# A change to a kernel

A Trainium2 kernel in raw Bass. Each change is traced through the code before it is run; then its result is given, and at the end why.

## The inputs

From the reference program:

~~~python
D_MODEL = 2048
BATCH = 1
SEQ = 256
DEPTH = 1
NUM_MIXERS = 2
N_GLA_LAYERS = (DEPTH + NUM_MIXERS - 1) // NUM_MIXERS
N_GDN_LAYERS = DEPTH // NUM_MIXERS
EPS = 1e-6
CHUNK = 64
PLE_DIM = 256
D_FF = ((8 * D_MODEL + 3 * 256 - 1) // (3 * 256)) * 256
GLA_HEADS = 4
GLA_DK = D_MODEL // (2 * GLA_HEADS)
GLA_DV = D_MODEL // GLA_HEADS
GLA_KEY_DIM = GLA_HEADS * GLA_DK
GLA_VAL_DIM = GLA_HEADS * GLA_DV
GLA_GATE_RANK = 16
GLA_GATE_NORM = 16.0
GLA_PROJ = 2 * GLA_KEY_DIM + 2 * GLA_VAL_DIM + 2 * GLA_GATE_RANK
GDN_QK_HEADS = D_MODEL // 128
GDN_V_HEADS = 2 * GDN_QK_HEADS
GDN_DK = 128
GDN_DV = 128
GDN_KEY_DIM = GDN_QK_HEADS * GDN_DK
GDN_VAL_DIM = GDN_V_HEADS * GDN_DV
GDN_CONV_DIM = 2 * GDN_KEY_DIM + GDN_VAL_DIM
CONV_W = 5
GDN_PROJ = GDN_CONV_DIM + GDN_VAL_DIM + 4 * GDN_V_HEADS
HEAD_DIM = 64
A_HEADS = 8
A_WIDTH = A_HEADS * HEAD_DIM
CHUNK_2 = 128
B_WIDTH = 768
CONV_WIDTH = 3
DILATION_PATTERNS = ((128, 1), (512, 4), (2048, 16))
D_FF_2 = 4 * D_MODEL
def setup_inputs(seed=0):
    out = dict(first_inputs(seed))
    for name, value in second_inputs(seed + 1).items():
        if name != "x":
            out[name + "_2"] = value
    return out
def setup_inputs(seed=0):
    import zlib
    import numpy as np
    out = dict(_drawn_inputs(seed))
    spreads = {}
    factors = {'ple_norm': 5.79,
     'attn_norm_2': 2.733,
     'q_norm_2': 44.828,
     'k_norm_2': 42.734,
     'mlp_norm_2': 11.393,
     'sgu_b_2': 4.743}
    for name, (base, spread) in spreads.items():
        noise = np.random.default_rng([zlib.crc32(name.encode()), seed]).standard_normal(out[name].shape)
        drawn = base * np.exp(spread * noise) if base else spread * noise
        out[name] = __import__('jax').numpy.asarray(drawn.astype(out[name].dtype))
    for name, factor in factors.items():
        out[name] = (out[name] * factor).astype(out[name].dtype)
    return out
~~~

## The kernel

This version passes the check below. Parts that the changes do not touch are left out, as marked.

~~~python
import numpy as np
import concourse.bass as bass
from concourse import mybir
from contextlib import ExitStack
F32 = mybir.dt.float32
F32R = mybir.dt.float32r
U32 = mybir.dt.uint32
ALU = mybir.AluOpType
ACT = mybir.ActivationFunctionType
AX = mybir.AxisListType
P = 128
T = 256
D = 2048
DT = D // P
EPS = 1e-6
RING = 8
KP = DT // 2
GLA_H = 4
GLA_U = 8
DV_T = 4
LEVELS = [1, 2, 4, 8, 16, 32, 64, 128]
FFN_HALVES = [24, 20]
MLP_HALF = 32
HD = 64
C_H = 12
# ... lines 26 to 31 stand in the diff
        self.name, self.k, self.groups, self.u = name, k, groups, u
        self.kp = k // 2
        self.slot0, self.group0 = slot0, group0
        self.iters = groups // u
# ... lines 36 to 44 left out
    for name, k, groups, u in order:
# ... lines 46 to 50 left out
STAGES, N_SLOTS = plan()
def build(nc, A, out):
    st = STAGES
    with ExitStack() as ctx:
        def sb(name, shape, dt=F32, where=ctx):
            return where.enter_context(nc.sbuf_tensor(name, shape, dt))
        def sem(name):
            return ctx.enter_context(nc.semaphore(name))
        raw = sb("raw", [P, RING, 2, T])
# ... lines 60 to 66 stand in the diff
        gain_fa = sb("gain_fa", [P, DT, 1])
        half = sb("half", [P, 2, T])
        total = sb("total", [P, 2, T])
        scaled = sb("scaled", [P, 2, T])
# ... lines 71 to 74 left out
        rs = sb("rs", [P, T])
        rs_final = sb("rs_final", [P, T])
        causal = sb("causal", [P, P])
        head_pair = sb("head_pair", [P, 2])
        qk_gain = sb("qk_gain", [P, 2])
        conv_w = sb("conv_w", [P, 6, 3])
        small = sb("small", [P, 6, 48])
        with ExitStack() as gla:
# ... lines 83 to 89 left out
            b_gate = sb("b_gate", [P, 2, GLA_U], where=gla)
            out_gain = sb("out_gain", [P, DV_T], where=gla)
        with ExitStack() as main:
# ... lines 93 to 100 stand in the diff
            lr_t = sb("lr_t", [P, T], where=early)
        with ExitStack() as ple:
            sb("pad_p", [P, 16 * T], where=ple)
            p_split = sb("p_split", [P, 2, 2, T], F32R, where=ple)
            p_raw = sb("p_raw", [P, 2, T], where=ple)
            rh_wide = sb("rh_wide", [P, 2 * GLA_H, P], where=ple)
# ... lines 107 to 123 stand in the diff
        lo_ready = sem("lo_ready")
        slots_used = sem("slots_used")
        half_ready = sem("half_ready")
        sum_done = sem("sum_done")
        evict_done = sem("evict_done")
        x_hi_ready = sem("x_hi_ready")
        tile_ready = sem("tile_ready")
        silu_done = sem("silu_done")
        prod_done = sem("prod_done")
# ... lines 133 to 136 left out
        norm_ms = sem("norm_ms")
        norm_root = sem("norm_root")
# ... lines 139 to 145 left out
        late_consts = sem("late_consts")
# ... lines 147 to 173 left out
        qk_sq = sem("qk_sq")
        hs_done = sem("hs_done")
        hs_ready = sem("hs_ready")
        rb_done = sem("rb_done")
        qn_ready = sem("qn_ready")
        sc_done = sem("sc_done")
        sc_read = sem("sc_read")
        nm_ready = sem("nm_ready")
        e_ready = sem("e_ready")
        ln_ready = sem("ln_ready")
        lm_ready = sem("lm_ready")
        wexp = sem("wexp")
        pw_ready = sem("pw_ready")
# ... lines 187 to 198 stand in the diff
            if not isinstance(n, int) or n > 0:
                eng.wait_ge(s, n)
        def first_time(it):
            return isinstance(it, int) and it == 0
        def iterate(eng, n, body):
            body(0)
            if n > 1:
                with eng.Fori(1, n) as it:
                    body(it)
        tiles_before = {"qk": 16}
        n = 16
# ... lines 210 to 220 stand in the diff
                for c in range(RING // 2):
                    wait(sp, lo_ready, RING * (t - 1) + 2 * c + 2)
                    sp.dma_start(raw[:, 2 * c:2 * c + 2], A["stream"][RING // 2 * t + c]).then_inc(raw_loaded[c], 16)
            sp.dma_start(ones[:], A["ones"]).then_inc(ones_loaded, 16)
            turn(0)
            for dst, src in ((ident, "ident"), (w_up, "w_up"), (b_gate, "b_gate"), (out_gain, "out_gain"), (masks, "masks"),
                             (causal, "causal"), (head_pair, "head_pair"), (qk_gain, "qk_gain"), (conv_w, "conv_w")):
                sp.dma_start(dst[:], A[src]).then_inc(consts, 16)
            with sp.Fori(1, N_SLOTS // RING) as t:
                turn(t)
            e0 = 2 * st["mlp_out1"].group0
            for j in range(DT):
# ... lines 233 to 238 stand in the diff
            return causal[:].rearrange("p (a i) -> p a i", a=1).broadcast_to([P, 8, P])
        @block.tensor
        def _(pe):
            def slot(n, r, kp, moving, banks, first, last):
                pe.wait_ge(lo_ready, n + 1)
                for a in range(2):
                    x = moving(2 * kp + a)
                    for b, bank in enumerate(banks):
# ... lines 247 to 249 left out
                        mm = pe.matmul(ps[:, bank, 0:T], w_lo[:, r, a, w], x[:, 0],
                                       start=False, stop=last and a == 1, skip_group_check=True)
                mm.then_inc(slots_used, 1)
            def groups(s, it, moving, needs=(), after_first=None, after=None):
# ... lines 254 to 267 left out
            def stage(name, moving, needs=(), after_first=None):
                iterate(pe, st[name].iters, lambda it: groups(st[name], it, moving, needs, after_first))
            def norm(k, cols):
                def go():
                    pe.wait_ge(sq_added, k)
                    for c in range(cols):
                        mm = pe.matmul(ps[:, 4, c * T:(c + 1) * T], ones[:], sq_sum[:, c], start=True, stop=True,
                                       skip_group_check=True)
                    mm.then_inc(norm_sum, 1)
                return go
# ... lines 278 to 356 left out
            for hd in range(GLA_H):
                for tt in range(2):
                    for d in range(DV_T):
                        n = hd * DV_T + d
                        mm = pe.matmul(ps[:, 6, tt * GLA_H + hd:tt * GLA_H + hd + 1],
# ... lines 362 to 366 left out
            for hd in range(GLA_H):
                for tt in range(2):
                    mm = pe.matmul(ps[:, 4 + hd // 2, (hd % 2) * T + tt * P:(hd % 2) * T + (tt + 1) * P],
# ... lines 370 to 372 left out
            tb = tiles_before
            stage("gla_out", lambda k: acts[:, k], [(2 * hd, tile_ready, tb["gla_out"] - 12 + 4 * hd) for hd in range(GLA_H)])
            stage("ffn_in0", lambda k: xs[:, k],
                  [(0, tile_ready, tb["ffn_in0"] - 2), (KP - 1, tile_ready, tb["ffn_in0"])], norm(16, 1))
            for n in range(2):
                s = st[f"ffn_out{n}"]
                if n:
                    stage("ffn_in1", lambda k: xs[:, k])
# ... lines 381 to 448 stand in the diff
                s = st[f"mlp_out{n}"]
                if n:
                    stage("mlp_in1", lambda k: xs[:, k])
# ... lines 452 to 461 left out
        def slots_body(s, it, split, finish, before, extra=None):
            for u in range(s.u):
                for kp in range(s.kp):
                    local = u * s.kp + kp
                    split(s.slot0 + it * s.body_slots + local, local % RING,
                          s.slot0 // RING + it * (s.body_slots // RING) + local // RING)
                    if 4 <= kp < 8:
                        if u > 0:
                            finish(s, it, u - 1, kp - 4)
                        elif not first_time(it):
                            finish(s, it - 1, s.u - 1, kp - 4)
                        elif before is not None:
                            finish(before, before.iters - 1, before.u - 1, kp - 4)
                    if extra is not None:
                        extra(u, kp)
        def slots_loop(eng, s, split, finish, before, extra=None):
            iterate(eng, s.iters, lambda it: slots_body(s, it, split, finish, before, extra if first_time(it) else None))
        @block.scalar
        def _(act):
            def split(n, r, turn):
# ... lines 482 to 485 left out
            def second(s, it, u, b):
# ... lines 487 to 491 left out
                elif kind:
                    act.wait_ge(prod_done, prods[s.name] + j + 1)
                    act.wait_ge(consts, 16 * N_CONST)
                    act.activation(acts[:, j, 0], prod[:, b], ACT.Copy).then_inc(x_hi_ready, 1)
                elif s.name in residual:
                    added, gain = residual[s.name]
                    act.wait_ge(evict_done, e + 1)
                    wait(act, sq_added, added + j - 1)
# ... lines 500 to 505 stand in the diff
            def third(s, it, u, b):
                if s.name == "ple_gate":
                    j = tile_of(s, it, u, b)
                    act.wait_ge(h_done, j + 1)
                    wait(act, sq_added, 32 + j - 1)
# ... lines 511 to 518 left out
            def finish(s, it, u, step):
                if step < 2:
                    halves(s, it, u, step)
                if 1 <= step < 3:
                    second(s, it, u, step - 1)
                if step == 3:
                    third(s, it, u, 0)
                    third(s, it, u, 1)
            def square_root(n):
                act.wait_ge(norm_ms, n)
                act.activation(root[:], ms[:], ACT.Sqrt).then_inc(norm_root, 1)
# ... lines 530 to 537 stand in the diff
            act.wait_ge(gains_loaded, 16)
            for c in range(4):
                act.wait_ge(x_loaded[c], 16)
                for j in range(4 * c, 4 * c + 4):
                    act.activation(xs[:, j, 0], h[:, j], ACT.Copy, scale=gains[:, 0, j]).then_inc(x_hi_ready, 1)
# ... lines 543 to 603 left out
            def y_hi(u, kp):
                if u == 0 and kp < GLA_H:
# ... lines 606 to 609 left out
                    act.activation(acts[:, tiles, 0], y[:, tiles], ACT.Copy).then_inc(x_hi_ready, 4)
                if (u, kp) == (0, 0):
                    ple_halves(7)
            stage("gla_out", None, y_hi)
            stage("ffn_in0", "gla_out", lambda u, kp: square_root(3) if (u, kp) == (1, 1) else None)
            stage("ffn_out0", "ffn_in0")
# ... lines 616 to 655 stand in the diff
            stage("mlp_out1", "mlp_in1")
            for step in range(2):
                finish(st["mlp_out1"], st["mlp_out1"].iters - 1, 1, step)
# ... lines 659 to 684 left out
        def _(dve):
            steps = [0]
            def link(ins):
                steps[0] += 1
                ins.then_inc(dve_step, 1)
                dve.wait_ge(dve_step, steps[0])
            def split(n, r, turn):
# ... lines 692 to 701 left out
            def first(s, it, u, b):
                e, j, name = add_halves(s, it, u, b), tile_of(s, it, u, b), s.name
                if name == "v":
                    wait(dve, vt_done, j // 2)
                    dve.tensor_tensor(scaled[:, b], total[:, b], rs[:], ALU.mult).then_inc(evict_done, 1)
                elif name in targets:
# ... lines 708 to 713 stand in the diff
                    dve.tensor_tensor(scaled[:, b], total[:, b], rs[:], ALU.mult).then_inc(evict_done, 1)
                elif hidden.get(name) == "swiglu":
                    dve.tensor_tensor(gate[:, b], total[:, b], rs[:], ALU.mult).then_inc(evict_done, 1)
                    dve.wait_ge(evict_done, e + 1)
                    dve.wait_ge(silu_done, prods[name] + j + 1)
                    wait(dve, tile_ready, tiles_in(name) + j - 1)
# ... lines 720 to 735 left out
            def tiles_in(name):
                return tiles_before[name]
            def then(s, it, u, b):
# ... lines 739 to 742 left out
                if kind:
                    dve.wait_ge(x_hi_ready, tiles_in(s.name) + j + 1)
                    dve.tensor_tensor(acts[:, j, 1], prod[:, b], acts[:, j, 0].bitcast(F32), ALU.subtract)\
                        .then_inc(tile_ready, 1)
                elif s.name in residual:
# ... lines 748 to 753 stand in the diff
                    dve.tensor_tensor(prod[:, b], act_gate[:, b], ple_val[:, j], ALU.mult).then_inc(prod_done, 1)
                    dve.wait_ge(prod_done, 44 + j + 1)
                    dve.tensor_tensor(h[:, j], h[:, j], prod[:, b], ALU.add).then_inc(h_done, 1)
# ... lines 757 to 763 left out
            def finish(s, it, u, step):
                if step < 2:
                    first(s, it, u, step)
                else:
                    then(s, it, u, step - 2)
                if step == 3:
                    last(s, it, u, 0)
                    last(s, it, u, 1)
            def stage(name, before, extra=None):
                slots_loop(dve, st[name], split, finish, st[before] if before else None, extra)
            def newton(out_, r, x, tmp):
                link(dve.reciprocal(out_, r))
                link(dve.tensor_tensor(tmp, out_, out_, ALU.mult))
                link(dve.tensor_tensor(tmp, tmp, x, ALU.mult))
                link(dve.tensor_scalar(tmp, tmp, -0.5, 1.5, ALU.mult, ALU.add))
                link(dve.tensor_tensor(out_, out_, tmp, ALU.mult))
# ... lines 780 to 949 left out
            def two_norms(u, kp):
                if (u, kp) == (1, 0):
                    norm_begin(5)
                if (u, kp) == (1, 2):
                    norm_end(5, rs_final[:])
                    link(dve.tensor_tensor(ms[:], rs_final[:], rs_final[:], ALU.mult))
                    link(dve.tensor_tensor(ms[:], ms[:], ps[:, 4, T:2 * T], ALU.mult))
                    dve.tensor_scalar(ms[:], ms[:], 1.0 / D, EPS, ALU.mult, ALU.add).then_inc(norm_ms, 1)
# ... lines 958 to 1052 stand in the diff
            stage("mlp_out1", "mlp_in1")
            for step in range(2):
                finish(st["mlp_out1"], st["mlp_out1"].iters - 1, 1, step)
def _slots(w):
    k, n = w.shape
    return w.reshape(k // 256, 2, P, n // T, T).transpose(3, 0, 2, 1, 4).reshape(-1, P, 2, T)
# ... lines 1059 to 1062 left out
def lay_out(inputs):
# ... lines 1064 to 1069 left out
    parts = [_slots(lr), _slots(w_in[:, 0:6144]), _slots(g["ple_w_proj"][0]), _slots(g["gla_w_out"][0])]
# ... lines 1071 to 1074 left out
        parts += [_slots(pair.reshape(D, k * T)), _slots(g["ffn_w_out"][0][cols])]
        at += k * P
    parts += [_slots(g["ple_w_gate"][0])]
# ... lines 1078 to 1084 stand in the diff
    stream = np.concatenate(parts)
    assert len(stream) == N_SLOTS
    stream = np.ascontiguousarray(stream.reshape(N_SLOTS // 2, 2, P, 2, T).transpose(0, 2, 1, 3, 4))
# ... lines 1088 to 1096 left out
    amask = np.stack([np.where(m, 0.0, NEG) for m in ok], 1).astype(f)
# ... lines 1098 to 1112 left out
        "qk_gain": np.stack([np.tile(g["q_norm_2"][0], 2), np.tile(g["k_norm_2"][0], 2)], 1),
# ... lines 1114 to 1130 left out
~~~

## The check

Each version is built for the chip and then run in the instruction-level simulator with its race detector on. The run must end, and the outputs must be finite and agree with the reference within bounds. A version can fail by a data race, a semaphore race, a deadlock, NaN or inf, wrong values, a read of memory that it has not written, or a refusal by the build. The simulator fills memory that was never written with NaN and refuses most reads of bytes that still belong to an earlier tile.

## Change 1, to the kernel above

~~~diff
--- before.py
+++ after.py
@@ -26,6 +26,7 @@
 N_IN2 = 44
 Q0, K0, V0, AV0, AU0, BC0, BX0, BB0 = 0, 6, 12, 18, 22, 26, 32, 38
 NEG = -1.0e38
+OUT2_ORDER = [0, 1, 2, 3, 10, 11, 12, 13, 4, 5, 6, 7, 14, 15, 8, 9]
 GAINS = ["mixer", "ffn", "ple", "final", "attn2", "mlp2"]
 class Stage:
     def __init__(self, name, k, groups, u, slot0, group0):
@@ -60,7 +61,17 @@
         w_hi = sb("w_hi", [P, RING, 2, T], F32R)
         w_lo = sb("w_lo", [P, RING, 2, T], F32R)
         h = sb("h", [P, DT, T])
-        xs = sb("xs", [P, DT, 2, T], F32R)
+        with ExitStack() as place:
+            xs = sb("xs", [P, DT, 2, T], F32R, where=place)
+        with ExitStack() as place:
+            prob = sb("prob", [P, C_H, 2, T], where=place)
+            amask = sb("amask", [P, 3, 2, T], where=place)
+            bias_a = sb("bias_a", [P, 4, P], where=place)
+        with ExitStack() as place:
+            sq_qk = sb("sq_qk", [P, 12, T], where=place)
+        with ExitStack() as place:
+            r_wide = sb("r_wide", [P, 2, 24, HD], where=place)
+        sb("xs_place", [P, 2 * DT * T])
         ones = sb("ones", [P, P])
         ident = sb("ident", [P, P])
         gains = sb("gains", [P, len(GAINS), DT, 1])
@@ -93,8 +104,8 @@
             acts = sb("acts", [P, MLP_HALF, 2, T], F32R, where=main)
             gate = sb("gate", [P, 2, T], where=main)
             act_gate = sb("act_gate", [P, 2, T], where=main)
+            sq = sb("sq", [P, 2, 2, T], where=main)
             prod = sb("prod", [P, 2, T], where=main)
-            sq = sb("sq", [P, 2, 2, T], where=main)
         with ExitStack() as early:
             sb("pad_early", [P, 64 * T], where=early)
             w_up = sb("w_up", [32, 2, GLA_U, P], where=early)
@@ -107,17 +118,12 @@
             sb("pad_ple", [P, 22 * T], where=ple)
             ple_val = sb("ple_val", [P, DT, T], where=ple)
         with ExitStack() as att:
-            prob = sb("prob", [P, C_H, 2, T], where=att)
-            amask = sb("amask", [P, 3, 2, T], where=att)
-            bias_a = sb("bias_a", [P, 4, P], where=att)
-            proj = sb("proj", [P, N_IN2, T], where=att)
+            sb("pad_in2", [P, 2 * DT * T], where=att)
+            proj = sb("proj", [P, BB0, T], where=att)
+            sb("pad_prod", [P, 4 * T], where=att)
             v2_nat = sb("v2_nat", [P, 2, 1280], where=att)
             prob_t = sb("prob_t", [P, 2, 2, T], where=att)
             sgu_wt = sb("sgu_wt", [P, 8, P], where=att)
-        with ExitStack() as over:
-            sq_qk = sb("sq_qk", [P, 12, T], where=over)
-        with ExitStack() as over:
-            r_wide = sb("r_wide", [P, 2, 24, HD], where=over)
         ps = ctx.enter_context(nc.psum_tensor("ps", [P, 8, 512], F32))
         raw_loaded = [sem(f"raw_loaded{i}") for i in range(RING // 2)]
         hi_ready = sem("hi_ready")
@@ -187,12 +193,17 @@
         pt_done = sem("pt_done")
         pt_read = sem("pt_read")
         yc_done = sem("yc_done")
+        yc_hi = sem("yc_hi")
+        yc_lo = sem("yc_lo")
         v2_done = sem("v2_done")
         v2_read = sem("v2_read")
         wm_ready = sem("wm_ready")
         ya_done = sem("ya_done")
+        ya_sum = sem("ya_sum")
         ya_ready = sem("ya_ready")
-        yb_ready = sem("yb_ready")
+        ya_hi = sem("ya_hi")
+        ya_lo = sem("ya_lo")
+        conv_step = sem("conv_step")
         N_CONST = 9
         block = ctx.enter_context(nc.Block())
         def wait(eng, s, n):
@@ -210,11 +221,12 @@
         for name in ("v", "og"):
             tiles_before[name] = n
         for name, made_before in (("gla_out", 16), ("ffn_in0", 16), ("ffn_out0", 24), ("ffn_in1", 0), ("ffn_out1", 20),
-                                  ("ple_gate", 16), ("in2", 16), ("out2", 16), ("mlp_in0", 16),
+                                  ("ple_gate", 16), ("in2", 16), ("out2", 6), ("mlp_in0", 16),
                                   ("mlp_out0", 32), ("mlp_in1", 0), ("mlp_out1", 32)):
             n += made_before
             tiles_before[name] = n
-        prods = {"ffn_in0": 0, "ffn_in1": 24, "mlp_in0": 60, "mlp_in1": 92}
+        prods = {"ffn_in0": 0, "ffn_in1": 24, "mlp_in0": 66, "mlp_in1": 98}
+        conv_prods = 60
         @block.sync
         def _(sp):
             def turn(t):
@@ -233,6 +245,14 @@
                 sp.wait_ge(evict_done, e0 + j + 1)
                 sp.dma_start(out[:, j], h[:, j]).then_inc(out_stored, 16)
             sp.wait_ge(out_stored, 16 * DT)
+        def through_in2(eng, body):
+            body(0)
+            with eng.Fori(1, 3) as it:
+                body(it)
+            for it in range(3, st["in2"].iters):
+                body(it)
+        def in2_group(s, it, u):
+            return it * s.u + u if s.name == "in2" and isinstance(it, int) else -1
         def y_tile(k):
             return 22 + k if k < 10 else 6 + k
         def causal3():
@@ -381,68 +401,87 @@
                 stage(s.name, lambda k: acts[:, k],
                       [(0, tile_ready, tb[s.name] - 2), (s.kp - 1, tile_ready, tb[s.name])])
             stage("ple_gate", lambda k: xs[:, k], [(0, tile_ready, tb["ple_gate"] - 2), (KP - 1, tile_ready, tb["ple_gate"])], norm(32, 1))
-            stage("in2", lambda k: acts[:, k],
-                  [(0, tile_ready, tb["in2"] - 2), (KP - 1, tile_ready, tb["in2"])], norm(48, 2))
-            pe.wait_ge(qk_sq, 1)
-            for tt in range(2):
-                for j in range(12):
-                    mm = pe.matmul(ps[:, 4, tt * 24 + 2 * j:tt * 24 + 2 * j + 2], sq_qk[:, j, tt * P:(tt + 1) * P],
-                                   head_pair[:], start=True, stop=True, skip_group_check=True)
-            mm.then_inc(hs_done, 1)
-            for n in range(5):
-                wait(pe, v2_read, n - 2)
-                for c in range(4):
-                    j, tt = (4 * n + c) % 10, (4 * n + c) // 10
-                    mm = pe.transpose(ps[:, 5 + n % 3, c * P:(c + 1) * P], proj[:, V0 + j, tt * P:(tt + 1) * P], ident[:])
-                mm.then_inc(v2_done, 1)
-            pe.wait_ge(hs_ready, 1)
-            pe.wait_ge(v2_read, 5)
-            for n in range(6):
-                wait(pe, qn_ready, 2 * (n - 3))
+            def head_squares():
+                pe.wait_ge(qk_sq, 2)
+                for tt in range(2):
+                    for j in range(12):
+                        mm = pe.matmul(ps[:, 4, tt * 24 + 2 * j:tt * 24 + 2 * j + 2], sq_qk[:, j, tt * P:(tt + 1) * P],
+                                       head_pair[:], start=True, stop=True, skip_group_check=True)
+                mm.then_inc(hs_done, 1)
+            def head_rstd(n):
+                wait(pe, qn_ready, 2 * (n - 2))
                 for c in range(2):
-                    j = 2 * n + c
                     for tt in range(2):
-                        r = r_wide[:, tt, 2 * j:2 * j + 2].rearrange("p a b -> p (a b)")
-                        mm = pe.matmul(ps[:, 4 + n % 4, c * T + tt * P:c * T + (tt + 1) * P],
-                                       r, ident[:],
+                        r = r_wide[:, tt, 4 * n + 2 * c:4 * n + 2 * c + 2].rearrange("p a b -> p (a b)")
+                        mm = pe.matmul(ps[:, 4 + n % 3, c * T + tt * P:c * T + (tt + 1) * P], r, ident[:],
                                        start=True, stop=True, skip_group_check=True)
                 mm.then_inc(rb_done, 1)
-            pe.wait_ge(qn_ready, 12)
-            for hd in range(C_H):
-                wait(pe, sc_read, 2 * (hd - 3))
+            def turn_v2(n):
+                pe.wait_ge(evict_done, 2 * st["in2"].group0 + V0 + 2 * n + 2)
+                wait(pe, v2_read, n)
+                for tt in range(2):
+                    for b in range(2):
+                        mm = pe.transpose(ps[:, 7, (2 * tt + b) * P:(2 * tt + b + 1) * P],
+                                          proj[:, V0 + 2 * n + b, tt * P:(tt + 1) * P], ident[:])
+                mm.then_inc(v2_done, 1)
+            def head_scores(hd):
+                pe.wait_ge(qn_ready, 12)
+                wait(pe, sc_read, 2 * (hd - 2))
                 j, rows = hd // 2, slice(HD * (hd % 2), HD * (hd % 2) + HD)
                 for tt in range(2):
-                    mm = pe.matmul(ps[:, 4 + hd % 4, tt * T:(tt + 1) * T], proj[rows, Q0 + j, tt * P:(tt + 1) * P],
+                    mm = pe.matmul(ps[:, 4 + hd % 3, tt * T:(tt + 1) * T], proj[rows, Q0 + j, tt * P:(tt + 1) * P],
                                    proj[rows, K0 + j], start=True, stop=True, skip_group_check=True)
                 mm.then_inc(sc_done, 1)
-            pe.wait_ge(wm_ready, 1)
-            pe.wait_ge(sum_done, 2 * st["out2"].group0)
-            for n in range(4):
+            def gating(n):
+                pe.wait_ge(wm_ready, 1)
+                pe.wait_ge(v2_read, 5)
+                wait(pe, ya_sum, n)
                 for c in range(2):
-                    mm = pe.matmul(ps[:, n, c * T:(c + 1) * T], v2_nat[:, c, 768 + n * P:768 + (n + 1) * P],
+                    mm = pe.matmul(ps[:, 7, c * T:(c + 1) * T], v2_nat[:, c, 768 + n * P:768 + (n + 1) * P],
                                    sgu_wt[:, 2 * n:2 * n + 2].rearrange("p a i -> p (a i)"), start=True, stop=True,
                                    skip_group_check=True)
                 mm.then_inc(ya_done, 1)
-            pe.wait_ge(sc_read, 24)
-            for hd in range(C_H + 1):
-                if hd < C_H:
-                    pe.wait_ge(pw_ready, 2 * (hd + 1))
-                    wait(pe, pt_read, hd - 1)
+            def turn_weights(hd):
+                pe.wait_ge(sc_read, 2 * C_H)
+                pe.wait_ge(pw_ready, 2 * (hd + 1))
+                wait(pe, pt_read, hd - 1)
+                for s_ in range(2):
+                    for tt in range(2):
+                        mm = pe.transpose(ps[:, 4 + hd % 2, s_ * T + tt * P:s_ * T + (tt + 1) * P],
+                                          prob[:, hd, tt, s_ * P:(s_ + 1) * P], ident[:])
+                mm.then_inc(pt_done, 1)
+            def weighted_v(j):
+                pe.wait_ge(pt_read, 2 * j + 2)
+                wait(pe, yc_lo, j)
+                for g in (2 * j, 2 * j + 1):
                     for s_ in range(2):
-                        for tt in range(2):
-                            mm = pe.transpose(ps[:, 4 + hd % 2, s_ * T + tt * P:s_ * T + (tt + 1) * P],
-                                              prob[:, hd, tt, s_ * P:(s_ + 1) * P], ident[:])
-                    mm.then_inc(pt_done, 1)
-                if hd:
-                    g = hd - 1
-                    pe.wait_ge(pt_read, g + 1)
-                    wait(pe, tile_ready, (tb["in2"] + g // 2 - 1) if g // 2 >= 2 else 0)
-                    for s_ in range(2):
-                        mm = pe.matmul(ps[HD * (g % 2):HD * (g % 2) + HD, 6 + (g // 2) % 2, 0:T],
-                                       v2_nat[:, s_, g * HD:(g + 1) * HD], prob_t[:, g % 2, s_], start=s_ == 0,
-                                       stop=s_ == 1, skip_group_check=True)
-                    mm.then_inc(yc_done, 1)
-            stage("out2", lambda k: acts[:, y_tile(k)], [(0, tile_ready, tb["out2"])])
+                        mm = pe.matmul(ps[HD * (g % 2):HD * (g % 2) + HD, 6, 0:T], v2_nat[:, s_, g * HD:(g + 1) * HD],
+                                       prob_t[:, g % 2, s_], start=s_ == 0, stop=s_ == 1, skip_group_check=True)
+                mm.then_inc(yc_done, 1)
+            def after_in2(g):
+                if g == 6:
+                    head_squares()
+                if g in (7, 8):
+                    pe.wait_ge(hs_ready, 1)
+                    for n in range(3 * (g - 7), 3 * (g - 6)):
+                        head_rstd(n)
+                if 7 <= g <= 11:
+                    turn_v2(g - 7)
+                if 9 <= g <= 12:
+                    for hd in range(3 * (g - 9), 3 * (g - 8)):
+                        head_scores(hd)
+                if 13 <= g <= 16:
+                    gating(g - 13)
+                if 16 <= g <= 21:
+                    weighted_v(g - 16)
+                if 15 <= g <= 20:
+                    turn_weights(2 * (g - 15))
+                    turn_weights(2 * (g - 15) + 1)
+            through_in2(pe, lambda it: groups(
+                st["in2"], it, lambda k: acts[:, k], [(0, tile_ready, tb["in2"] - 2), (KP - 1, tile_ready, tb["in2"])],
+                norm(48, 2), (lambda u: after_in2(2 * it + u)) if isinstance(it, int) else None))
+            stage("out2", lambda k: acts[:, y_tile(OUT2_ORDER[k])],
+                  [(0, ya_lo, 4), (2, yc_lo, 4), (4, tile_ready, tb["out2"] - 2), (6, yc_lo, 6), (7, tile_ready, tb["out2"])])
             stage("mlp_in0", lambda k: xs[:, k],
                   [(0, tile_ready, tb["mlp_in0"] - 2), (KP - 1, tile_ready, tb["mlp_in0"])], norm(64, 1))
             for n in range(2):
@@ -500,6 +539,9 @@
                     act.wait_ge(consts, 16 * N_CONST)
                     act.activation(xs[:, j, 0], h[:, j], ACT.Copy, scale=gains[:, gain, j]).then_inc(x_hi_ready, 1)
                     act.activation(sq[:, b, 0], h[:, j], ACT.Square).then_inc(sq_ready, 1)
+                elif in2_group(s, it, u) >= BB0 // 2:
+                    act.wait_ge(prod_done, conv_prods + j - BB0 + 1)
+                    act.activation(acts[:, y_tile(4 + j - BB0), 0], prod[:, b], ACT.Copy).then_inc(x_hi_ready, 1)
                 elif s.name == "ple_gate":
                     act.wait_ge(evict_done, e + 1)
                     act.activation(act_gate[:, b], scaled[:, b], ACT.Sigmoid).then_inc(silu_done, 1)
@@ -530,8 +572,8 @@
             def stage(name, before, extra=None):
                 slots_loop(act, st[name], split, finish, st[before] if before else None, extra)
             def yc_split(j):
-                act.wait_ge(yc_done, 2 * j + 2)
-                act.activation(acts[:, 16 + j, 0], ps[:, 6 + j % 2, 0:T], ACT.Copy).then_inc(x_hi_ready, 1)
+                act.wait_ge(yc_done, j + 1)
+                act.activation(acts[:, y_tile(10 + j), 0], ps[:, 6, 0:T], ACT.Copy).then_inc(yc_hi, 1)
             act.dma_start(gains[:], A["gains"]).then_inc(gains_loaded, 16)
             for c in range(4):
                 act.dma_start(h[:, 4 * c:4 * c + 4], A["x"][:, 4 * c:4 * c + 4]).then_inc(x_loaded[c], 16)
@@ -616,40 +658,54 @@
             stage("ffn_in1", "ffn_out0")
             stage("ffn_out1", "ffn_in1")
             stage("ple_gate", "ffn_out1", lambda u, kp: square_root(4) if (u, kp) == (1, 1) else None)
-            stage("in2", "ple_gate", lambda u, kp: square_root(4 + kp) if u == 1 and kp in (1, 2) else None)
-            for step in range(4):
-                finish(st["in2"], st["in2"].iters - 1, 0 + st["in2"].u - 1, step)
-            act.wait_ge(slots_used, st["out2"].slot0)
-            for dst, src in ((amask, "amask"), (bias_a, "bias_a"), (sgu_wt, "sgu_wt")):
-                act.dma_start(dst[:], A[src]).then_inc(late_consts, 16)
-            act.wait_ge(evict_done, 2 * (st["in2"].group0 + 6))
-            act.activation(sq_qk[:], proj[:, Q0:V0], ACT.Square).then_inc(qk_sq, 1)
-            act.wait_ge(norm_ms, 7)
-            act.activation(small[:, 2], small[:, 1], ACT.Sqrt).then_inc(norm_root, 1)
-            for hd in range(C_H):
-                for tt in range(2):
-                    i = 2 * hd + tt
-                    act.wait_ge(nm_ready, i + 1)
-                    act.activation(prob[:, hd, tt], prob[:, hd, tt], ACT.Exp, bias=small[:, 1, i:i + 1],
-                                   accum_out=small[:, 2, i:i + 1]).then_inc(e_ready, 1)
-            act.wait_ge(e_ready, 24)
-            act.activation(small[:, 3, 0:24], small[:, 2, 0:24], ACT.Ln).then_inc(ln_ready, 1)
-            act.wait_ge(lm_ready, 1)
-            act.activation(small[:, 4, 0:24], small[:, 4, 0:24], ACT.Exp).then_inc(wexp, 1)
-            for hd in range(C_H):
-                act.wait_ge(pt_done, hd + 1)
-                wait(act, yc_done, hd - 1)
-                act.activation(prob_t[:, hd % 2], ps[:, 4 + hd % 2].rearrange("p (a t) -> p a t", a=2), ACT.Copy)\
-                    .then_inc(pt_read, 1)
-                if hd % 2 == 1 and hd >= 3:
-                    yc_split(hd // 2 - 1)
-            yc_split(5)
-            act.wait_ge(ya_ready, 1)
-            act.activation(acts[:, 22:26, 0], proj[:, AU0:AU0 + 4], ACT.Copy).then_inc(x_hi_ready, 4)
-            act.wait_ge(yb_ready, 1)
-            act.wait_ge(tile_ready, tiles_before["in2"] + 10)
-            act.activation(acts[:, 26:32, 0], proj[:, BB0:BB0 + 6], ACT.Copy).then_inc(x_hi_ready, 6)
-            stage("out2", None)
+            def during_in2(w, kp):
+                if w == 1 and kp in (1, 2):
+                    square_root(4 + kp)
+                if (w, kp) == (1, 7):
+                    for dst, src in ((amask, "amask"), (bias_a, "bias_a"), (sgu_wt, "sgu_wt")):
+                        act.dma_start(dst[:], A[src]).then_inc(late_consts, 16)
+                if (w, kp) in ((6, 7), (7, 0)):
+                    part = w - 6
+                    act.wait_ge(evict_done, 2 * st["in2"].group0 + 6 * part + 6)
+                    act.activation(sq_qk[:, 6 * part:6 * part + 6], proj[:, 6 * part:6 * part + 6], ACT.Square)\
+                        .then_inc(qk_sq, 1)
+                if (w, kp) == (8, 0):
+                    act.wait_ge(norm_ms, 7)
+                    act.activation(small[:, 2], small[:, 1], ACT.Sqrt).then_inc(norm_root, 1)
+                if 8 <= w <= 12 and kp == 7:
+                    n = w - 8
+                    act.wait_ge(v2_done, n + 1)
+                    act.activation(v2_nat[:, :, 2 * n * P:(2 * n + 2) * P], ps[:, 7].rearrange("p (a c) -> p a c", a=2),
+                                   ACT.Copy).then_inc(v2_read, 1)
+                if 11 <= w <= 14 and kp < 3:
+                    hd = 3 * (w - 11) + kp
+                    for tt in range(2):
+                        i = 2 * hd + tt
+                        act.wait_ge(nm_ready, i + 1)
+                        act.activation(prob[:, hd, tt], prob[:, hd, tt], ACT.Exp, bias=small[:, 1, i:i + 1],
+                                       accum_out=small[:, 2, i:i + 1]).then_inc(e_ready, 1)
+                if (w, kp) == (14, 3):
+                    act.wait_ge(e_ready, 24)
+                    act.activation(small[:, 3, 0:24], small[:, 2, 0:24], ACT.Ln).then_inc(ln_ready, 1)
+                if (w, kp) == (15, 0):
+                    act.wait_ge(lm_ready, 1)
+                    act.activation(small[:, 4, 0:24], small[:, 4, 0:24], ACT.Exp).then_inc(wexp, 1)
+                if 15 <= w <= 18 and kp == 1:
+                    n = w - 15
+                    act.wait_ge(ya_ready, n + 1)
+                    act.activation(acts[:, y_tile(n), 0], proj[:, AU0 + n], ACT.Copy).then_inc(ya_hi, 1)
+                if 16 <= w <= 21 and kp == 7:
+                    for hd in (2 * (w - 16), 2 * (w - 16) + 1):
+                        act.wait_ge(pt_done, hd + 1)
+                        wait(act, yc_done, w - 16)
+                        act.activation(prob_t[:, hd % 2], ps[:, 4 + hd % 2].rearrange("p (a t) -> p a t", a=2), ACT.Copy)\
+                            .then_inc(pt_read, 1)
+                if 17 <= w <= 21 and kp == 7:
+                    yc_split(w - 17)
+            s = st["in2"]
+            through_in2(act, lambda it: slots_body(s, it, split, finish, st["ple_gate"],
+                        (lambda u, kp: during_in2(2 * it + u, kp)) if isinstance(it, int) else None))
+            stage("out2", "in2", lambda u, kp: yc_split(5) if (u, kp) == (0, 6) else None)
             stage("mlp_in0", "out2", lambda u, kp: square_root(8) if (u, kp) == (1, 1) else None)
             stage("mlp_out0", "mlp_in0")
             stage("mlp_in1", "mlp_out0")
@@ -708,6 +764,13 @@
                     t = targets[name]
                     flat = t[:] if name == "og" else t[:].rearrange("p a b t -> p (a b) t")
                     dve.tensor_tensor(flat[:, j], total[:, b], rs[:], ALU.mult).then_inc(evict_done, 1)
+                elif in2_group(s, it, u) >= BB0 // 2:
+                    c = j - BB0
+                    dve.tensor_tensor(scaled[:, b], total[:, b], rs[:], ALU.mult).then_inc(evict_done, 1)
+                    dve.wait_ge(evict_done, e + 1)
+                    wait(dve, tile_ready, tiles_in("in2") + c - 1)
+                    dve.wait_ge(conv_step, 4 * (c // 2) + 4)
+                    dve.tensor_tensor(prod[:, b], scaled[:, b], proj[:, BC0 + c], ALU.mult).then_inc(prod_done, 1)
                 elif name == "in2":
                     dve.tensor_tensor(proj[:, j], total[:, b], rs[:], ALU.mult).then_inc(evict_done, 1)
                 elif hidden.get(name) == "swiglu" and u % 2 == 0:
@@ -748,6 +811,11 @@
                     dve.wait_ge(x_hi_ready, tiles_in(s.name) + j + 1)
                     dve.scalar_tensor_tensor(out=xs[:, j, 1], in0=h[:, j], scalar=gains[:, residual[s.name][1], j],
                                              in1=xs[:, j, 0].bitcast(F32), op0=ALU.mult, op1=ALU.subtract)\
+                        .then_inc(tile_ready, 1)
+                elif in2_group(s, it, u) >= BB0 // 2:
+                    dve.wait_ge(x_hi_ready, tiles_in("in2") + j - BB0 + 1)
+                    y = y_tile(4 + j - BB0)
+                    dve.tensor_tensor(acts[:, y, 1], prod[:, b], acts[:, y, 0].bitcast(F32), ALU.subtract)\
                         .then_inc(tile_ready, 1)
                 elif s.name == "ple_gate":
                     dve.wait_ge(silu_done, 44 + j + 1)
@@ -958,95 +1026,127 @@
                 if (u, kp) == (1, 3):
                     norm_end(6, rs[:])
                     link(dve.tensor_tensor(rs[:], rs[:], rs_final[:], ALU.mult))
-            stage("in2", "ple_gate", two_norms)
-            for step in range(4):
-                finish(st["in2"], st["in2"].iters - 1, st["in2"].u - 1, step)
-            dve.wait_ge(evict_done, 2 * st["out2"].group0)
-            dve.wait_ge(hs_done, 1)
-            dve.tensor_scalar(small[:, 1], ps[:, 4, 0:48], 1.0 / HD, EPS, ALU.mult, ALU.add).then_inc(norm_ms, 1)
-            for n in range(5):
-                dve.wait_ge(v2_done, n + 1)
-                for c in range(4):
-                    j, tt = (4 * n + c) % 10, (4 * n + c) // 10
-                    ins = dve.tensor_copy(v2_nat[:, tt, j * P:(j + 1) * P], ps[:, 5 + n % 3, c * P:(c + 1) * P])
-                ins.then_inc(v2_read, 1)
-            dve.wait_ge(norm_root, 7)
-            newton(small[:, 0], small[:, 2], small[:, 1], small[:, 3])
-            link(dve.tensor_scalar(qk_gain[:, 0:1], qk_gain[:, 0:1], HD ** -0.5, None, ALU.mult))
-            wide = small[:, 0:1].rearrange("p o (a h) -> p (o a) h", a=2).rearrange("p a (h o) -> p a h o", o=1)
-            dve.tensor_copy(r_wide[:], wide.broadcast_to([P, 2, 24, HD])).then_inc(hs_ready, 1)
-            for j in range(12):
-                dve.wait_ge(rb_done, j // 2 + 1)
-                dve.scalar_tensor_tensor(out=proj[:, Q0 + j], in0=proj[:, Q0 + j], scalar=qk_gain[:, j // 6:j // 6 + 1],
-                                         in1=ps[:, 4 + (j // 2) % 4, (j % 2) * T:(j % 2 + 1) * T], op0=ALU.mult,
-                                         op1=ALU.mult).then_inc(qn_ready, 1)
-            dve.wait_ge(late_consts, 64)
-            dve.tensor_tensor(sgu_wt[:], sgu_wt[:], causal3(), ALU.mult).then_inc(wm_ready, 1)
-            dve.wait_ge(qk_sq, 1)
-            for hd in range(C_H):
+            def score_out(hd):
                 dve.wait_ge(sc_done, hd + 1)
                 for tt in range(2):
                     i = 2 * hd + tt
-                    dve.tensor_tensor_reduce(prob[:, hd, tt], ps[:, 4 + hd % 4, tt * T:(tt + 1) * T],
+                    dve.tensor_tensor_reduce(prob[:, hd, tt], ps[:, 4 + hd % 3, tt * T:(tt + 1) * T],
                                              amask[:, hd // 4, tt], 1.0, 2 * NEG, ALU.add, ALU.max,
                                              small[:, 0, i:i + 1]).then_inc(sc_read, 1)
                     dve.wait_ge(sc_read, i + 1)
                     dve.tensor_scalar(small[:, 1, i:i + 1], small[:, 0, i:i + 1], -1.0, None, ALU.mult).then_inc(nm_ready, 1)
-            dve.wait_ge(late_consts, 64)
-            for n in range(4):
+            def qk_scaled(n):
+                dve.wait_ge(rb_done, n + 1)
+                for j in (2 * n, 2 * n + 1):
+                    dve.scalar_tensor_tensor(out=proj[:, Q0 + j], in0=proj[:, Q0 + j], scalar=qk_gain[:, j // 6:j // 6 + 1],
+                                             in1=ps[:, 4 + n % 3, (j % 2) * T:(j % 2 + 1) * T], op0=ALU.mult,
+                                             op1=ALU.mult).then_inc(qn_ready, 1)
+            mx, den, lse, wt, s5 = (small[:, k, 0:24] for k in (0, 2, 3, 4, 5))
+            g3 = lse.rearrange("p (g x) -> p g x", g=3)
+            w3 = wt.rearrange("p (g x) -> p g x", g=3)
+            d3 = den.rearrange("p (g x) -> p g x", g=3)
+            def pattern_logits():
+                dve.wait_ge(ln_ready, 1)
+                link(dve.tensor_tensor(lse, lse, mx, ALU.add))
+                link(dve.tensor_tensor(s5[:, 0:8], g3[:, 0], g3[:, 1], ALU.max))
+                link(dve.tensor_tensor(s5[:, 0:8], s5[:, 0:8], g3[:, 2], ALU.max))
+                for g in range(3):
+                    ins = dve.tensor_tensor(w3[:, g], g3[:, g], s5[:, 0:8], ALU.subtract)
+                ins.then_inc(lm_ready, 1)
+            def pattern_shares():
+                dve.wait_ge(wexp, 1)
+                link(dve.tensor_tensor(s5[:, 8:16], w3[:, 0], w3[:, 1], ALU.add))
+                link(dve.tensor_tensor(s5[:, 8:16], s5[:, 8:16], w3[:, 2], ALU.add))
+                for g in range(3):
+                    ins = dve.tensor_tensor(d3[:, g], d3[:, g], s5[:, 8:16], ALU.mult)
+                link(ins)
+                link(dve.reciprocal(den, den))
+                link(dve.tensor_tensor(wt, wt, den, ALU.mult))
+            def weights(first_i, last_i):
+                for i in range(first_i, last_i):
+                    dve.tensor_scalar(prob[:, i // 2, i % 2], prob[:, i // 2, i % 2], wt[:, i:i + 1], None, ALU.mult)\
+                        .then_inc(pw_ready, 1)
+            def gated(n):
                 dve.wait_ge(ya_done, n + 1)
                 for hf in range(2):
                     rows = slice(HD * hf, HD * hf + HD)
-                    src = ps[rows, n].rearrange("p (c a i) -> p c a i", c=2, a=2)[:, :, hf]
+                    src = ps[rows, 7].rearrange("p (c a i) -> p c a i", c=2, a=2)[:, :, hf]
                     ins = dve.tensor_tensor(proj[rows, AV0 + n].rearrange("p (c i) -> p c i", c=2), src,
                                             bias_a[rows, n:n + 1].broadcast_to([HD, 2, P]), ALU.add)
-            link(ins)
-            dve.tensor_tensor(proj[:, AU0:AU0 + 4], proj[:, AU0:AU0 + 4], proj[:, AV0:AV0 + 4], ALU.mult).then_inc(ya_ready, 1)
-            bx, bc, bb = proj[:, BX0:BX0 + 6], proj[:, BC0:BC0 + 6], proj[:, BB0:BB0 + 6]
-            link(dve.tensor_tensor(bx, bx, bc, ALU.mult))
-            for j in range(6):
-                ins = dve.tensor_scalar(bc[:, j], bx[:, j], conv_w[:, j, 2:3], None, ALU.mult)
-            link(ins)
-            for lag in (1, 2):
-                for j in range(6):
-                    ins = dve.scalar_tensor_tensor(out=bc[:, j, lag:T], in0=bx[:, j, 0:T - lag],
-                                                   scalar=conv_w[:, j, 2 - lag:3 - lag], in1=bc[:, j, lag:T],
-                                                   op0=ALU.mult, op1=ALU.add)
-                link(ins)
-            dve.tensor_tensor(bb, bb, bc, ALU.mult).then_inc(yb_ready, 1)
-            dve.wait_ge(ln_ready, 1)
-            mx, den, lse, wt, s5 = (small[:, k, 0:24] for k in (0, 2, 3, 4, 5))
-            link(dve.tensor_tensor(lse, lse, mx, ALU.add))
-            g3 = lse.rearrange("p (g x) -> p g x", g=3)
-            w3 = wt.rearrange("p (g x) -> p g x", g=3)
-            link(dve.tensor_tensor(s5[:, 0:8], g3[:, 0], g3[:, 1], ALU.max))
-            link(dve.tensor_tensor(s5[:, 0:8], s5[:, 0:8], g3[:, 2], ALU.max))
-            for g in range(3):
-                ins = dve.tensor_tensor(w3[:, g], g3[:, g], s5[:, 0:8], ALU.subtract)
-            ins.then_inc(lm_ready, 1)
-            dve.wait_ge(wexp, 1)
-            link(dve.tensor_tensor(s5[:, 8:16], w3[:, 0], w3[:, 1], ALU.add))
-            link(dve.tensor_tensor(s5[:, 8:16], s5[:, 8:16], w3[:, 2], ALU.add))
-            for g in range(3):
-                ins = dve.tensor_tensor(den.rearrange("p (g x) -> p g x", g=3)[:, g],
-                                        den.rearrange("p (g x) -> p g x", g=3)[:, g], s5[:, 8:16], ALU.mult)
-            link(ins)
-            link(dve.reciprocal(den, den))
-            link(dve.tensor_tensor(wt, wt, den, ALU.mult))
-            for i in range(24):
-                dve.tensor_scalar(prob[:, i // 2, i % 2], prob[:, i // 2, i % 2], wt[:, i:i + 1], None, ALU.mult)\
-                    .then_inc(pw_ready, 1)
-            for j in range(6):
-                dve.wait_ge(x_hi_ready, tiles_before["in2"] + j + 1)
-                dve.tensor_tensor(acts[:, 16 + j, 1], ps[:, 6 + j % 2, 0:T], acts[:, 16 + j, 0].bitcast(F32), ALU.subtract)\
-                    .then_inc(tile_ready, 1)
-            dve.wait_ge(x_hi_ready, tiles_before["in2"] + 10)
-            dve.tensor_tensor(acts[:, 22:26, 1], proj[:, AU0:AU0 + 4], acts[:, 22:26, 0].bitcast(F32), ALU.subtract)\
-                .then_inc(tile_ready, 4)
-            dve.wait_ge(x_hi_ready, tiles_before["in2"] + 16)
-            dve.tensor_tensor(acts[:, 26:32, 1], proj[:, BB0:BB0 + 6], acts[:, 26:32, 0].bitcast(F32), ALU.subtract)\
-                .then_inc(tile_ready, 6)
-            stage("out2", None)
+                ins.then_inc(ya_sum, 1)
+                dve.wait_ge(ya_sum, n + 1)
+                dve.tensor_tensor(proj[:, AU0 + n], proj[:, AU0 + n], proj[:, AV0 + n], ALU.mult).then_inc(ya_ready, 1)
+            def convolution(m, step):
+                for j in (2 * m, 2 * m + 1):
+                    z, c = proj[:, BX0 + j], proj[:, BC0 + j]
+                    if step == 0:
+                        ins = dve.tensor_tensor(z, z, c, ALU.mult)
+                    elif step == 1:
+                        ins = dve.tensor_scalar(c, z, conv_w[:, j, 2:3], None, ALU.mult)
+                    else:
+                        lag = step - 1
+                        ins = dve.scalar_tensor_tensor(out=c[:, lag:T], in0=z[:, 0:T - lag], scalar=conv_w[:, j, 2 - lag:3 - lag],
+                                                       in1=c[:, lag:T], op0=ALU.mult, op1=ALU.add)
+                ins.then_inc(conv_step, 1)
+            def yc_lo_part(j):
+                dve.wait_ge(yc_hi, j + 1)
+                y = y_tile(10 + j)
+                dve.tensor_tensor(acts[:, y, 1], ps[:, 6, 0:T], acts[:, y, 0].bitcast(F32), ALU.subtract).then_inc(yc_lo, 1)
+            def during_in2(w, kp):
+                if w < 2:
+                    two_norms(w, kp)
+                if (w, kp) == (6, 0):
+                    dve.wait_ge(late_consts, 64)
+                    dve.tensor_tensor(sgu_wt[:], sgu_wt[:], causal3(), ALU.mult).then_inc(wm_ready, 1)
+                if (w, kp) == (7, 7):
+                    dve.wait_ge(hs_done, 1)
+                    dve.tensor_scalar(small[:, 1], ps[:, 4, 0:48], 1.0 / HD, EPS, ALU.mult, ALU.add).then_inc(norm_ms, 1)
+                if (w, kp) == (8, 1):
+                    dve.wait_ge(norm_root, 7)
+                    newton(small[:, 0], small[:, 2], small[:, 1], small[:, 3])
+                    link(dve.tensor_scalar(qk_gain[:, 0:1], qk_gain[:, 0:1], HD ** -0.5, None, ALU.mult))
+                if w == 8 and kp in (1, 2):
+                    rstd = small[:, 0, 24 * (kp - 1):24 * kp].rearrange("p (h o) -> p h o", o=1)
+                    ins = dve.tensor_copy(r_wide[:, kp - 1], rstd.broadcast_to([P, 24, HD]))
+                    if kp == 2:
+                        ins.then_inc(hs_ready, 1)
+                if w in (8, 9) and kp == 7:
+                    qk_scaled(3 * (w - 8))
+                if w in (9, 10) and kp < 2:
+                    qk_scaled(3 * (w - 9) + 1 + kp)
+                if 10 <= w <= 13 and kp == 7:
+                    score_out(3 * (w - 10))
+                if 11 <= w <= 14 and kp < 2:
+                    score_out(3 * (w - 11) + 1 + kp)
+                if (w, kp) == (14, 6):
+                    pattern_logits()
+                if (w, kp) == (15, 1):
+                    pattern_shares()
+                if w == 15 and kp in (2, 3):
+                    weights(4 * (kp - 2), 4 * (kp - 1))
+                if w in (16, 17) and kp < 4:
+                    weights(8 * (w - 15) + 2 * kp, 8 * (w - 15) + 2 * kp + 2)
+                if 14 <= w <= 17 and kp == 7:
+                    gated(w - 14)
+                if 15 <= w <= 18 and kp == 3:
+                    n = w - 15
+                    dve.wait_ge(ya_hi, n + 1)
+                    dve.tensor_tensor(acts[:, y_tile(n), 1], proj[:, AU0 + n], acts[:, y_tile(n), 0].bitcast(F32),
+                                      ALU.subtract).then_inc(ya_lo, 1)
+                if 18 <= w <= 20 and kp < 4:
+                    wait(dve, conv_step, 4 * (w - 18) + kp)
+                    convolution(w - 18, kp)
+                if 18 <= w <= 21 and kp == 0:
+                    yc_lo_part(w - 18)
+            def last_yc(u, kp):
+                if (u, kp) == (0, 0):
+                    yc_lo_part(4)
+                if (u, kp) == (0, 7):
+                    yc_lo_part(5)
+            s = st["in2"]
+            through_in2(dve, lambda it: slots_body(s, it, split, finish, st["ple_gate"],
+                        (lambda u, kp: during_in2(2 * it + u, kp)) if isinstance(it, int) else None))
+            stage("out2", "in2", last_yc)
             stage("mlp_in0", "out2", norm_hook(8, 6))
             stage("mlp_out0", "mlp_in0")
             stage("mlp_in1", "mlp_out0")
@@ -1078,7 +1178,8 @@
     w2 = g["w_in_2"][0]
     e = np.cumsum([0, 512, 512, 768, 768, 768, 768, 768, 768])
     c = [w2[:, e[i]:e[i + 1]] for i in range(8)]
-    parts += [_slots(np.concatenate([c[5], c[6], c[7], c[1], c[0], c[3], c[4], c[2]], 1)), _slots(g["w_out_2"][0])]
+    parts += [_slots(np.concatenate([c[5], c[6], c[7], c[1], c[0], c[3], c[4], c[2]], 1)),
+              _slots(g["w_out_2"][0].reshape(DT, P, D)[OUT2_ORDER].reshape(D, D))]
     for n in range(2):
         cols = slice(n * MLP_HALF * P, (n + 1) * MLP_HALF * P)
         parts += [_slots(g["w_mlp_in_2"][0][:, cols]), _slots(g["w_mlp_out_2"][0][cols])]
~~~

### Trace

1. Hunks in order.
- `OUT2_ORDER` is added, and `_slots(g["w_out_2"]...)` is permuted by it.
- `prob`, `amask`, `bias_a`, and separately `sq_qk` and `r_wide`, now alias `xs`. `sq` and `prod` swap places.
- `att` gets `pad_in2`, a `proj` of 38 tiles, and `pad_prod`.
- New semaphores `yc_hi`, `yc_lo`, `ya_sum`, `ya_hi`, `ya_lo`, `conv_step`; `yb_ready` goes. Counts: `made_before` of out2 becomes 6, `prods` shift to 66 and 98, `conv_prods = 60`.
- `through_in2` and `in2_group` are new. PE, ACT and DVE mixer work moves between in2 groups, on banks 4 to 7.
- BB tiles go through `scaled` and `prod` instead of `proj`.

2. Space and overlays, in fp32 words. `xs` has 16·2·256 = 8192. `prob` 6144 + `amask` 1536 + `bias_a` 512 = 8192, an exact fit. `sq_qk` and `r_wide` take 3072 each. In `main`, `acts` ends at 16384, `gate` at 16896, `act_gate` at 17408, `sq` at 18432, `prod` at 18944. `proj` runs 8192 to 17920 and `pad_prod` to 18944, so `prod` stays clear. in2 reads `acts[0..15]`, below 8192. BX tiles 32..37 lie on `gate`, `act_gate` and the first half of `sq`, whose earlier users finished in ple_gate.

3. Do y tiles overwrite live `proj`? `acts[16+m]` covers `proj[2m, 2m+1]`. YA n covers tiles 12+2n and 13+2n; these are V, and for n=3 AV0 and AV1, read earlier by `turn_v2` and `gated`. YB c=0 covers AV2/3, c=1 and c=2 cover AU, and c=3..5 cover BC pairs. c=5 lands on BC4/BC5 after `prod_done` of c=5. YC covers Q/K, after the scores. Each writer waits on a later semaphore than the last reader.

4. Group indices: it = 0, the loop for 1 and 2, then 3..10, so static groups w are 0, 1 and 6..21. `in2_group` returns -1 for a loop variable and 19..21 for BB. The last BB group is finished in out2's first group, with `st["in2"].iters - 1` = 10 (22 groups, u = 2; the u value is in omitted lines but the old `finish` and hooks agree).

5. Deadlock? The ring is 8 slots, one in2 group, so ACT and DVE can reach (g+1, 7) while PE stands in `after_in2(g)`.
- g=7: `hs_ready` comes at DVE (8,2), fed by `norm_ms` at (7,7) and ACT's root at (8,0).
- g=8: rstd n=5 needs `qn_ready` 6, made at (9,1).
- g=9: scores need 12, at (10,1). g=12: hd 11 needs `sc_read` 18, at (13,1).
- g=15: `pw_ready` 2 and 4 at (15,2).
- g=17: `weighted_v(1)` needs `pt_read` 4 at (17,7) and `yc_lo` 1 at (18,0).
- g=21: `pt_read` 12 at (21,7), `yc_lo` 5 at out2 (0,0).
None looks beyond the ring.

6. PSUM. Bank 4 `head_squares` data is read before `hs_ready`, then `head_rstd` rotates over 4..6 on `qn_ready`. Scores rotate on `sc_read`; `turn_weights` waits `sc_read` 24. Bank 6 serves YC: `yc_done`, ACT, `yc_hi`, DVE, `yc_lo`, next PE write. Bank 7 serves V turns through `v2_read`, then gating through `v2_read` 5 and `ya_sum`. These chains close the bank conflicts.

7. `xs` overlays. The `amask` DMA at (1,7) follows ACT's split of slot 15 of in2, whose guard is in omitted lines; ring reuse would imply ple_gate's slots were consumed. `sq_qk` is read before `hs_done`; DVE waits that before writing `r_wide`. `prob[0]` is written at (10,7) after `qn_ready` 12 and `sc_done`.

8. Counts and order. `prod_done`: ple ends at 60, conv at 66, MLP starts at 66. out2: k 0..3 are YA, 4..7 YC 0..3, 8..11 YB 0..3, 12..13 YC 4..5, 14..15 YB 4..5. The needs `(2, yc_lo, 4)`, `(4, tile_ready, tb-2)`, `(6, yc_lo, 6)` and `(7, tile_ready, tb)` match, and the weight rows use the same order.

9. DVE reading its own writes: are new reads behind a wait? The code puts one before such reads: `link`, `dve.wait_ge(sc_read, i + 1)`, `dve.wait_ge(evict_done, e + 1)`. The removed tail began with `dve.wait_ge(evict_done, 2 * st["out2"].group0)`, which covered BX and BC for the convolution. What replaces it?
- Step 0 is `dve.tensor_tensor(z, z, c, ALU.mult)` behind `wait(dve, conv_step, 4 * (w - 18) + kp)`.
- m=0, (18,0): reads BX tiles 32, 33, evicted at (17,4) and (17,5). `gated(3)` at (17,7) then waits `ya_sum` 4, an increment issued after those evictions. Covered.
- m=1, (19,0): reads tiles 34, 35. Group 17 is evicted at (18,4) and (18,5) by `dve.tensor_tensor(proj[:, j], total[:, b], rs[:], ALU.mult)`. The wait is `conv_step` 4, incremented at (18,3), before both writes.
- m=2, (20,0): tiles 36, 37 are evicted at (19,4), (19,5); `conv_step` 8 came at (19,3).

10. Could another wait cover tile 35? `yc_lo_part(1)` stands after the convolution at (19,0). The splits at (18,6), (18,7), (19,0) depend on ACT's hi parts, on slots used from group 18's first slots, and on raw loads behind `lo_ready` of (18,1) or so. ACT at (18,7) waits `pt_done` 6 and `yc_done` 2, PE work after group 17, whose DVE side is `yc_lo` 1 at (18,0). None follows the eviction at (18,5). Tile 34 is probably covered by the sum wait of b=1 in omitted `add_halves`; tile 35 has no such successor. The DVE split's own waits are also omitted.

11. Does distance save it? The Trainium skill's VectorE page says the DRAIN does not make a same-engine read-after-write safe, but measured that one intervening DVE op removes the staleness. Three splits intervene, so the value should be right. A race detector that asks for a semaphore would still flag it; its exact rule for distant ops is not printed. The code's own `link` after six-op groups points to the strict rule.

12. Remaining DVE reads: convolution steps 1..3 wait on `conv_step`; BB products wait on `evict_done` and `conv_step`; `weights` follows `link`; `gated` follows `sc_read` waits. These close.

13. Weighing: space, counts, banks and progress hold on the printed lines. The one open access is DVE's read of `proj[:, BX0 + 3]` at (19,0), and likewise `BX0 + 5` at (20,0), after its own eviction with no wait in between. The forecast is a data race reported there, with a pass the main alternative if the detector accepts the intervening ops.

Verdict before the run: it fails with a data race (chance of passing: 45 in 100).

### Result

The version failed with a data race.

~~~text
RaceCondition: Single-core race (core 0)
READ(proj) without proper synchronization with prior op WRITE(proj) which is DVE instruction #2025, but this READ is only synchronized with DVE instructions through #2024.
Prior Instruction I-17165 : DVE TensorTensor wait:S[sum_done]>=252 out=[dt.float32@proj_set+8960:[[9728, 128], [1, 256]]] in=[dt.float32@total_set+256:[[512, 128], [1, 256]], dt.float32@rs_set:[[256, 128], [1, 256]]] op=AluOpType.mult  update:S[evict_done]++1
Current Instruction I-17174 : DVE TensorTensor out=[dt.float32@proj_set+8960:[[9728, 128], [1, 256]]] in=[dt.float32@proj_set+8960:[[9728, 128], [1, 256]], dt.float32@proj_set+7424:[[9728, 128], [1, 256]]] op=AluOpType.mult  update:S[conv_step]++1
~~~

## Trying a fix

Steps 9 to 11 found this fault. The message's offset 8960 is tile 35, `BX0 + 3`: I-17165, DVE #2025, evicts it at (18,5), and I-17174, `convolution(1, 0)`, reads it, covered only through #2024. A repair must wait for `evict_done`; step 0 is shared, so `BX0 + 5` is mended too.

~~~diff
--- before.py
+++ after.py
@@ -1078,4 +1078,6 @@
                 dve.tensor_tensor(proj[:, AU0 + n], proj[:, AU0 + n], proj[:, AV0 + n], ALU.mult).then_inc(ya_ready, 1)
             def convolution(m, step):
+                if step == 0:
+                    dve.wait_ge(evict_done, 2 * st["in2"].group0 + BX0 + 2 * m + 2)
                 for j in (2 * m, 2 * m + 1):
                     z, c = proj[:, BX0 + j], proj[:, BC0 + j]
~~~

The wait counts 34, 36 and 38 evictions of in2 at (18,0), (19,0) and (20,0). Each is exactly what DVE has already issued, so tiles 33, 35 and 37 are covered and no deadlock arises. No space or bank changes. The remaining risk is a second fault hidden behind the first, in the BB tiles, the YC split or the reuse of `xs` in out2; the printed waits seem to close those, though several lines are left out. Chance of passing: 77 in 100.

The patched version passed the check.

The run confirms the patch on the simulator; the patched version was not run on a chip. The wait orders each multiply after its own evictions and so cures the fault, and no part of the change is given up. The try's "must wait for `evict_done`" is too strict: a wait on any count that a DVE compute instruction raises after the eviction and before the multiply would serve as well, as `ya_sum` does for tiles 32 and 33. At (18,0) it repeats cover that `gated(3)` already gave, and at kp 0 it makes the caller's `conv_step` wait redundant. The cover for `BX0 + 5` was not tested alone.

## Why change 1 failed

A DVE read of bytes that DVE wrote needs a semaphore wait that counts the write or something ordered after it, or an explicit drain; program order is not enough. The message shows the rule, and the Trainium skill's VectorE page gives the reason. Before the change, `dve.wait_ge(evict_done, 2 * st["out2"].group0)` protected these reads. That page also measured that one intervening DVE op removes staleness, and several intervene here, so a chip is likely unharmed; not run on a chip.

The trace in hindsight. The forecast was right. Steps 9 and 10 decided it and hold: the first set the `conv_step` wait against the evictions, the second excluded other cover for tile 35. Step 10's guess that tile 34 is "probably covered" rested on left-out `add_halves`; the message fits it, since the multiply of tile 34 comes first and was not reported. Step 11's doubt about the detector is settled: intervening ops do not satisfy it. Step 7 leaned on omitted split guards, and no race there showed in the passing run. Step 9's second place, tiles 36 and 37, was not reported before the run stopped; the patched version waits on `evict_done` there too.

To carry over. When DVE work moves from behind a wait for a whole stage into the stage's loop, check that each first read waits on a count incremented by its own producer or later, and not on a counter that reached its value before the write.
